# A change to a kernel

A Trainium2 kernel in raw Bass for eight cores. Each change is traced through the code before it is run; then its result is given, and at the end why.

## The inputs

From the reference program:

~~~python
D_MODEL = 2048
BATCH = 1
SEQ = 2048
DEPTH = 1
CHUNK = 64
N_META = 16
D_MIX = D_MODEL
HEAD_DIM = 64
D_ATTN = D_MIX // 2
N_HEADS = D_ATTN // HEAD_DIM
N_KV_HEADS = max(1, N_HEADS // 8)
Q_PER_KV = N_HEADS // N_KV_HEADS
D_KV = N_KV_HEADS * HEAD_DIM
WINDOW = 128
WINDOW_CHUNKS = WINDOW // CHUNK
D_POOL = D_MIX - D_ATTN
POOL_SIZES = (2, 4, 8, 16)
N_POOL_GROUPS = len(POOL_SIZES)
POOL_GROUP = D_POOL // N_POOL_GROUPS
D_IN = D_ATTN + 2 * D_KV + D_ATTN + 2 * D_POOL
ROPE_THETA = 10000.0
EPS = 1e-5
NEG = -1e30
kernel_name = "hybrid_swa_sink_pool_meta_block"
_drawn_inputs = setup_inputs
def setup_inputs(seed: int = 0) -> dict:
    key = jax.random.key(seed)
    ks = jax.random.split(key, 10)
    f32 = jnp.float32
    x = jax.random.normal(ks[0], (BATCH, SEQ, D_MODEL), f32)
    meta_tokens = jax.random.normal(ks[1], (N_META, D_MODEL), f32)
    norm_gain = 1.0 + 0.02 * jax.random.normal(ks[2], (DEPTH, D_MODEL), f32)
    w_in = jax.random.normal(ks[3], (DEPTH, D_MODEL, D_IN), f32) * D_MODEL ** -0.5
    attn_sinks = 0.5 * jax.random.normal(ks[4], (DEPTH, N_HEADS), f32)
    pool_w = jax.random.normal(ks[5], (DEPTH, N_POOL_GROUPS, POOL_GROUP, POOL_GROUP), f32) * POOL_GROUP ** -0.5
    pool_scale = 1.0 + 0.1 * jax.random.normal(ks[6], (DEPTH, D_POOL), f32)
    w_out = jax.random.normal(ks[7], (DEPTH, D_MIX, D_MODEL), f32) * D_MIX ** -0.5
    final_norm_gain = 1.0 + 0.02 * jax.random.normal(ks[8], (D_MODEL,), f32)
    return {"x": x, "meta_tokens": meta_tokens, "norm_gain": norm_gain, "w_in": w_in,
            "attn_sinks": attn_sinks, "pool_w": pool_w, "pool_scale": pool_scale,
            "w_out": w_out, "final_norm_gain": final_norm_gain}
def setup_inputs(seed=0):
    import zlib
    import numpy as np
    out = dict(_drawn_inputs(seed))
    spreads = {}
    factors = {'meta_tokens': 2.91, 'norm_gain': 5.422, 'attn_sinks': 8.0, 'final_norm_gain': 2.86}
    for name, (base, spread) in spreads.items():
        noise = np.random.default_rng([zlib.crc32(name.encode()), seed]).standard_normal(out[name].shape)
        drawn = base * np.exp(spread * noise) if base else spread * noise
        out[name] = __import__('jax').numpy.asarray(drawn.astype(out[name].dtype))
    for name, factor in factors.items():
        out[name] = (out[name] * factor).astype(out[name].dtype)
    return out
~~~

## The kernel

This version passes the check below. Parts that the changes do not touch are left out, as marked.

~~~python
from contextlib import ExitStack
import concourse.bass as bass
import numpy as np
from concourse import mybir
F32 = mybir.dt.float32
F32R = mybir.dt.float32r
ALU = mybir.AluOpType
ACT = mybir.ActivationFunctionType
AX_X = mybir.AxisListType.X
ts = bass.ts
CORES = 8
P = 128
D = 2048
KT = D // P
SEQ = 2048
TOK = SEQ // CORES
TILES = TOK // P
META = 16
CHUNK = 64
DH = 64
HALF = DH // 2
HEADS = 16
KVH = 2
PAIRS = HEADS // 2
PPK = PAIRS // KVH
BAND = 2 * CHUNK
KEYS = BAND + META
WINDOWS = TOK // CHUNK
D_ATTN = HEADS * DH
D_POOL = D - D_ATTN
GROUPS = 4
GROUP = D_POOL // GROUPS
HIST = 16
HALO = P
COLS = HALO + TOK
U0 = HALO - HIST
UCOLS = HIST + TOK
EPS = 1e-5
NEG = -1e30
BANK = 512
COL_Q, COL_K = 0, D_ATTN
COL_GA = D_ATTN + 2 * KVH * DH
COL_U = COL_GA + D_ATTN
COL_GP = COL_U + D_POOL
D_IN = COL_GP + D_POOL
UNIT = 1024
Q_UNITS = KT * BANK // UNIT
KV_COLS = 2 * KVH * DH
KV_UNITS = KT * KV_COLS // UNIT
U_TILES = D_POOL // P
U_UNITS = KT * P // UNIT
A_TILES = D_ATTN // P
GATES = D // P
OUTS = D // BANK
def _sequence():
    s = []
    for i in range(KV_UNITS):
        s += [("q", 0, 2 * i), ("q", 0, 2 * i + 1), ("kv", 0, i)]
    s += [("q", 1, i) for i in range(Q_UNITS)]
    s += [("gate", j, i) for j in range(A_TILES) for i in range(U_UNITS)]
    s += [("u", j, i) for j in range(U_TILES) for i in range(U_UNITS)]
    s += [("gate", j, i) for j in range(A_TILES, GATES) for i in range(U_UNITS)]
    s.insert(s.index(("u", 6, 1)), ("pw", 0, 0))
    s.insert(s.index(("gate", A_TILES + 3, 0)), ("pw", 1, 0))
    s += [("out", c, i) for c in range(OUTS) for i in range(Q_UNITS)]
    return s
SEQUENCE = _sequence()
UNITS = len(SEQUENCE)
AT = {u: n for n, u in enumerate(SEQUENCE)}
AT_Q1, AT_OUT = AT["q", 1, 0], AT["out", 0, 0]
PW_AT = [AT["pw", w, 0] for w in range(2)]
U_END = [AT["u", j, U_UNITS - 1] for j in range(U_TILES)]
GATE_END = [AT["gate", j, U_UNITS - 1] for j in range(GATES)]
FEATURES = [(kind, j) for kind, j, i in SEQUENCE if kind in ("u", "gate") and i == 0]
FEATURE_NO = {f: m for m, f in enumerate(FEATURES)}
OUT_END = [AT["out", c, Q_UNITS - 1] for c in range(OUTS)]
HALO_STEP = 4
HALO_STEPS = KT // HALO_STEP
RAW_RING, W_RING = 3, 4
EARLY_RING = 7
EARLY = 3 * EARLY_RING
EXTRA = 4
LAST_SLOTS = W_RING + EXTRA
def slot_of(n):
    if n < AT_OUT:
        return n % W_RING
    i = (n - AT_OUT) % LAST_SLOTS
    return (AT_OUT + i) % W_RING if i < W_RING else i
def freed_by(n):
    if n < AT_OUT + W_RING:
        return n - W_RING + 1
    if n < AT_OUT + LAST_SLOTS:
        return AT_OUT
    return n - LAST_SLOTS + 1
def raw_slot(n):
    return n % EARLY_RING if n < EARLY else n % RAW_RING
def raw_use(n):
    if n < EARLY:
        return n // EARLY_RING
    return EARLY // EARLY_RING + n // RAW_RING - EARLY // RAW_RING
def raw_freed_by(n):
    if n < EARLY:
        return n - EARLY_RING + 1
    if n < EARLY + RAW_RING:
        return EARLY - EARLY_RING + raw_slot(n) + 1
    return n - RAW_RING + 1
def _split_times():
    times, done = [], 2
    for n in range(UNITS):
        ahead = W_RING - 1
        if n >= AT_OUT:
            ahead = min(LAST_SLOTS - 1, W_RING - 1 + (n - AT_OUT) // 2)
        end = min(UNITS, n + ahead + 1)
        times.append(range(done, end))
        done = max(done, end)
    return times
SPLITS_AT = _split_times()
HALO_SQUARES_AT = [AT["kv", 0, g] + 1 for g in range(HALO_STEPS)]
SQUARES_AT = [6 + i for i in range(KT // 2)]
RSTD_AT = AT_Q1 + 2
RSTD_ROW_AT = AT_Q1 + 4
K_AT = AT_Q1 + 11
Q_AT = (AT_Q1 + 9, AT_Q1 + 15)
SCORES_AT = (30, 36, 44, 53)
PROBS_AT = {(c, v): SCORES_AT[c] + 5 + 3 * v for c in range(WINDOWS) for v in range(KVH)}
ATTEND_AT = {(c, v): SCORES_AT[c] + 8 + 3 * v for c in range(WINDOWS) for v in range(KVH)}
PV_AT = [max(ATTEND_AT[c, KVH - 1], GATE_END[A_TILES - 1] + 2) + 1 for c in range(WINDOWS)]
MIX_AT = [max(PV_AT[2 * t + 1], SCORES_AT[-1] + 8) + 1 for t in range(TILES)]
POOLED_AT = [U_END[j] + 3 for j in range(U_TILES)]
POOLED_HIGH_AT = [POOLED_AT[j] if j < 4 else max(POOLED_AT[j], PW_AT[0] + 1) for j in range(U_TILES)]
X_SUMS = KT // 2 - 1 + HALO_STEPS - 1
SUM_ORDER = (("own", 1), ("halo", 1), ("own", 2), ("own", 3), ("halo", 2), ("own", 4), ("own", 5), ("own", 6),
             ("halo", 3), ("own", 7))
H_AT = [UNITS // 4 + 4 * i for i in range(2 * TILES)]
LAST_PIECES = [(0, slice(0, BANK)), (1, slice(0, BANK // 2)), (1, slice(BANK // 2, BANK))]
LAST_BANKS = (0, 1, 4)
LAST_PIECE = [max(i for i, (s, _) in enumerate(LAST_PIECES) if s == t) for t in range(TILES)]
PARTS = OUTS + 1
F_SUM, F_BASE, F_MS, F_RSTD = range(PARTS, PARTS + 4)
FIRST = 2
FIRST_X_ACT = 2
WARM_UP = 4
N_CONST = 6
def build(nc, x_t, x_halo_t, x_own, weights, gain, sinks, pool_scale, fgain, rope_c, ident_c, mask_c, out):
    ctx = ExitStack()
    with ctx:
        def sb(name, shape, dt=F32, where=ctx):
            return where.enter_context(nc.sbuf_tensor(name, shape, dt))
        def sem(name):
            return ctx.enter_context(nc.semaphore(name))
        raw = sb("raw", [P, RAW_RING, UNIT])
        wh = sb("wh", [P, W_RING, UNIT], F32R)
        wl = sb("wl", [P, W_RING, UNIT], F32R)
        h = sb("h", [P, TILES, D])
        region = ExitStack()
        xw_h = sb("xw_h", [P, EXTRA, UNIT], F32R, region)
        xw_l = sb("xw_l", [P, EXTRA, UNIT], F32R, region)
        region.close()
        act = sb("act", [P, KT, 2, COLS], F32R)
        act_h, act_l = act[:, :, 0, :], act[:, :, 1, :]
        region = ExitStack()
        q_tok = sb("q_tok", [P, TILES, D_ATTN], where=region)
        before = ExitStack()
        xt = sb("xt", [P, KT, TOK], where=before)
        halo_t = sb("halo_t", [P, KT, HALO], where=before)
        before.close()
        qhl = sb("qhl", [P, TILES, HEADS // 2, 2, DH], F32R, region)
        q_t = sb("q_t", [P, TILES, 2, HEADS, CHUNK], F32R, region)
        region.close()
        mix_h = sb("mix_h", [P, KT, TOK], F32R)
        mix_l = sb("mix_l", [P, KT, TOK], F32R)
        region = ExitStack()
        sq = sb("sq", [P, 2, TOK], where=region)
        sq_sum = sb("sq_sum", [P, 2, TOK], where=region)
        halo_sum = sb("halo_sum", [P, HALO_STEP, HALO], where=region)
        ones = sb("ones", [P, 2], where=region)
        region.close()
        region = ExitStack()
        dif_h = sb("dif_h", [P, 4, TOK], F32R, region)
        dif_l = sb("dif_l", [P, 4, TOK], F32R, region)
        region.close()
        h_squares = sb("h_squares", [P, TILES, 2, BANK])
        gate = sb("gate", [P, 2, TOK])
        tanh = sb("tanh", [P, 2, TOK])
        region = ExitStack()
        kv_tok = sb("kv_tok", [P, 1 + TILES, KV_COLS], where=region)
        k_twice = sb("k_twice", [P, 1 + TILES, KVH, 2, DH], where=region)
        k_cos = sb("k_cos", [P, 1 + TILES, KVH * DH], where=region)
        k_sin = sb("k_sin", [P, 1 + TILES, KVH * DH], where=region)
        q_sin = sb("q_sin", [P, TILES, BANK], where=region)
        v_raw = sb("v_raw", [P, TILES, KVH * DH], where=region)
        rope = sb("rope", [P, 1 + TILES, 3 * HALF], where=region)
        rope_q = sb("rope_q", [P, TILES, 3 * HALF], where=region)
        region.close()
        mixed = sb("mixed", [P, KT, TOK])
        region = ExitStack()
        fg = sb("fg", [P, D], where=region)
        region.close()
        kwin_h = sb("kwin_h", [P, WINDOWS, KVH, KEYS], F32R)
        kwin_l = sb("kwin_l", [P, WINDOWS, KVH, KEYS], F32R)
        VCOLS = (2 * KVH + 1) * DH
        v_h = sb("v_h", [P, WINDOWS, VCOLS], F32R)
        v_l = sb("v_l", [P, WINDOWS, VCOLS], F32R)
        vm = sb("vm", [96, VCOLS], F32R)
        prob = sb("prob", [P, PAIRS, KEYS])
        p_h = sb("p_h", [P, PPK * P], F32R)
        p_l = sb("p_l", [P, PPK * P], F32R)
        pm = sb("pm", [96, PPK * P], F32R)
        rstd_row = sb("rstd_row", [P, UCOLS])
        u_buf = sb("u_buf", [P, 2, UCOLS])
        s_a = sb("s_a", [P, UCOLS])
        s_b = sb("s_b", [P, UCOLS])
        dif = sb("dif", [P, 2, TOK])
        ident = sb("ident", [P, P])
        ident_r = sb("ident_r", [P, P], F32R)
        gain_c = sb("gain_c", [P, KT])
        pscale = sb("pscale", [P, U_TILES])
        sink_c = sb("sink_c", [P, PAIRS])
        mask = sb("mask", [P, 1])
        stat = sb("stat", [P, 2, 7, PAIRS])
        nrm = sb("nrm", [P, 2, 1 + TILES])
        fin = sb("fin", [P, TILES, PARTS + 4])
        half_c = sb("half_c", [P, 1 + TILES])
        ps = ctx.enter_context(nc.psum_tensor("ps", [P, 8, BANK], F32))
        gain_in, const_in, zeroed, ident_ready, h_in = (
            sem("gain_in"), sem("const_in"), sem("zeroed"), sem("ident_ready"), sem("h_in"))
        x_first = [sem(f"x_first{k}") for k in range(2 * FIRST)]
        w_first = [sem(f"w_first{k}") for k in range(2 * FIRST)]
        x_in = [sem(f"x_in{i}") for i in range(KT // 2)]
        raw_in = [sem(f"raw_in{i}") for i in range(EARLY_RING)]
        w_high, w_low, unit_done, acc_done = sem("w_high"), sem("w_low"), sem("unit_done"), sem("acc_done")
        halo_in = [sem(f"halo_in{g}") for g in range(HALO_STEPS)]
        halo_hi, halo_lo, halo_sq = sem("halo_hi"), sem("halo_lo"), sem("halo_sq")
        half_high, half_low, x_hi, x_lo = sem("half_high"), sem("half_low"), sem("x_hi"), sem("x_lo")
        x_sums, x_ms, rstd_ready, rope_scaled = sem("x_sums"), sem("x_ms"), sem("rstd_ready"), sem("rope_scaled")
        x_sq_act, rstd_wide, rstd_tp, rstd_ev = sem("x_sq_act"), sem("rstd_wide"), sem("rstd_tp"), sem("rstd_ev")
        q_evac, q_chain, q_rot, q_hi, q_lo, q_tp, q_ev_a, q_ev_v = (
            sem("q_evac"), sem("q_chain"), sem("q_rot"), sem("q_hi"), sem("q_lo"), sem("q_tp"), sem("q_ev_a"),
            sem("q_ev_v"))
        kv_evac, k_chain, k_rot, k_tp, k_hi, k_lo = (
            sem("kv_evac"), sem("k_chain"), sem("k_rot"), sem("k_tp"), sem("k_hi"), sem("k_lo"))
        v_moved, v_hi, v_lo = sem("v_moved"), sem("v_hi"), sem("v_lo")
        f_evac, u_sum, dif_ready, dif_hi, dif_lo = (
            sem("f_evac"), sem("u_sum"), sem("dif_ready"), sem("dif_hi"), sem("dif_lo"))
        y_evac, g_halves = sem("y_evac"), sem("g_halves")
        s_done, s_chain, max_ready, exp_done, r_ready, p_norm = (
            sem("s_done"), sem("s_chain"), sem("max_ready"), sem("exp_done"), sem("r_ready"), sem("p_norm"))
        p_tp, pm_hi, pt_hi, pt_lo, pv_done, pv_evac = (
            sem("p_tp"), sem("pm_hi"), sem("pt_hi"), sem("pt_lo"), sem("pv_done"), sem("pv_evac"))
        g_tanh, g_silu, att_hi, att_lo, mix_f, mix_hi, mix_lo = (
            sem("g_tanh"), sem("g_silu"), sem("att_hi"), sem("att_lo"), sem("mix_f"), sem("mix_hi"), sem("mix_lo"))
        fg_in, h_sum, h_sq, h_gain = sem("fg_in"), sem("h_sum"), sem("h_sq"), sem("h_gain")
        f_sum, f_base, f_ms, f_r, out_a, out_v, stored = (
            sem("f_sum"), sem("f_base"), sem("f_ms"), sem("f_r"), sem("out_a"), sem("out_v"), sem("stored"))
        rstd_b = sq[:].rearrange("p s c -> p (s c)")[:, 0:COLS].rearrange("p (t c) -> p t c", c=P)
        def out_bank(c, t):
            return 2 * ((c + 1) % 2) + t
        def fin_at(t, i):
            return fin[:, t, i:i + 1]
        def heads(ap, n):
            return ap.rearrange("p (h d) -> p h d", h=n)
        early_raw = h[:].rearrange("p t (s c) -> p (t s) c", c=UNIT)
        def raw_buf(n):
            i = raw_slot(n)
            return raw[:, i, :] if i < RAW_RING else early_raw[:, i - RAW_RING, :]
        def split_slot(n, base, extra):
            s = slot_of(n)
            return base[:, s, :] if s < W_RING else extra[:, s - W_RING, :]
        def history(j):
            return 2 << (j // 2)
        def pool_tile_sums(j):
            return sum(i // 2 + 1 for i in range(j + 1))
        def v_blocks(ap):
            return ap[..., DH:VCOLS].rearrange("p w (v d) -> p w v d", v=KVH)[..., 0:DH]
        def pad_v(v, first):
            return v[:].rearrange("p (t c) d -> p t c d", c=2)[:, :, first, :]
        def meta_v(v, row):
            return v[row:row + META, DH:VCOLS].rearrange("p (v d) -> p v d", v=KVH)[:, :, 0:DH]
        def key_parts(kwin):
            by_chunk = kwin[:].rearrange("p (t c) v k -> p c v t k", c=2)
            for v in range(KVH):
                for c in range(2):
                    lo = CHUNK * (c + 1)
                    yield (by_chunk[:, c, v, :, 0:BAND],
                           ps[:, 6 + v, lo:lo + TILES * P].rearrange("p (t k) -> p t k", t=TILES))
            for v in range(KVH):
                yield kwin[:, :, v, BAND:KEYS], ps[:, 6 + v, 0:META].unsqueeze(1).broadcast_to([P, WINDOWS, META])
        block = ctx.enter_context(nc.Block())
        @block.sync
        def _(sp):
            def load(n):
                if n >= EARLY_RING:
                    sp.wait_ge(w_low, raw_freed_by(n))
                sp.dma_start(raw_buf(n), weights[n]).then_inc(raw_in[raw_slot(n)], 16)
            for n in range(FIRST):
                for half in range(2):
                    k, cols = 2 * n + half, ts(half, BANK)
                    sp.dma_start(raw_buf(n)[:, cols], weights[n, :, cols]).then_inc(w_first[k], 16)
                    if k >= FIRST_X_ACT:
                        sp.dma_start(xt[:, k, :], x_t[n, :, half, :]).then_inc(x_first[k], 16)
            for n in range(FIRST, AT_Q1):
                kind, _, i = SEQUENCE[n]
                if kind == "kv":
                    sp.dma_start(halo_t[:, ts(i, HALO_STEP), :], x_halo_t[i]).then_inc(halo_in[i], 16)
                else:
                    sp.dma_start(xt[:, 2 * i:2 * i + 2, :], x_t[i]).then_inc(x_in[i], 16)
                load(n)
            consts = [(ident[:], ident_c), (rope[:], rope_c), (mask[:], mask_c), (pscale[:], pool_scale)]
            consts += [(sink_c[CHUNK * a:CHUNK * (a + 1), :], sinks[a:a + 1, :].broadcast_to([CHUNK, PAIRS]))
                       for a in range(2)]
            for dst, src in consts:
                sp.dma_start(dst, src).then_inc(const_in, 16)
            for n in range(AT_Q1, UNITS):
                load(n)
                if n in H_AT:
                    t, half = divmod(H_AT.index(n), 2)
                    if t == 0 and half == 0:
                        sp.wait_ge(w_low, EARLY)
                    cols = ts(half, D // 2)
                    sp.dma_start(h[:, t, cols], x_own[t, :, cols]).then_inc(h_in, 16)
                if n == AT_OUT:
                    sp.wait_ge(s_done, WINDOWS)
                    sp.dma_start(fg[:], fgain.broadcast_to([P, D])).then_inc(fg_in, 16)
            for t in range(TILES):
                for i, (scaled, c) in enumerate(((out_v, 2), (out_a, 0), (out_v, 3), (out_a, 1))):
                    sp.wait_ge(scaled, 2 * t + i // 2 + 1)
                    sp.dma_start(out[ts(t, P), ts(c, BANK)], h[:, t, ts(c, BANK)]).then_inc(stored, 16)
            sp.wait_ge(stored, 16 * OUTS * TILES)
        @block.gpsimd
        def _(pool):
            nc.gpsimd.memset(half_c[:], -0.5).then_inc(zeroed, 1)
            nc.gpsimd.memset(s_a[:], 0.0).then_inc(zeroed, 1)
            nc.gpsimd.memset(ones[:], 1.0).then_inc(zeroed, 1)
            for done, (rows, i) in enumerate(SUM_ORDER):
# ... lines 335 to 366 left out
            def divide(c):
                pool.wait_ge(r_ready, c + 1)
                for v in range(KVH):
                    js = slice(PPK * v, PPK * (v + 1))
                    nc.gpsimd.tensor_tensor(
                        prob[:, js, :], prob[:, js, :],
                        stat[:, c % 2, 5, js].unsqueeze(2).broadcast_to([P, PPK, KEYS]), ALU.mult).then_inc(p_norm, 1)
            for n in range(UNITS):
                for c in range(WINDOWS):
                    if n == SCORES_AT[c] + 3:
# ... lines 377 to 391 left out
        def _(act):
            def copy(dst, src, scale=1.0):
                return nc.scalar.activation(dst, src, ACT.Copy, scale=scale)
# ... lines 395 to 414 left out
            def input_high(k):
                if k < 2 * FIRST:
                    act.wait_ge(x_first[k], 16)
                else:
                    act.wait_ge(x_in[k // 2], 16)
                copy(act_h[:, k, HALO:COLS], xt[:, k, :], gain_c[:, k:k + 1]).then_inc(x_hi, 1)
            def halo_high(g):
                act.wait_ge(halo_in[g], 16)
                for k in range(HALO_STEP * g, HALO_STEP * (g + 1)):
                    copy(act_h[:, k, 0:HALO], halo_t[:, k, :], gain_c[:, k:k + 1]).then_inc(halo_hi, 1)
            def halo_squares(g):
                act.wait_ge(halo_lo, HALO_STEP * (g + 1))
                here = halo_t[:, ts(g, HALO_STEP), :]
                nc.scalar.activation(here, here, ACT.Square).then_inc(halo_sq, 1)
            def squares(i):
                act.wait_ge(x_lo, 2 * i + 2)
                here = xt[:, 2 * i:2 * i + 2, :]
                nc.scalar.activation(here, here, ACT.Square).then_inc(x_sq_act, 1)
            def group_done(n, t, earlier):
                if t < TILES - 1:
                    act.wait_ge(acc_done, earlier + 1)
                else:
                    act.wait_ge(unit_done, n + 1)
            def queries(g):
                for t in range(TILES):
                    group_done(AT["q", g, Q_UNITS - 1], t, 0 if g == 0 else 3)
                    copy(q_tok[:, t, ts(g, BANK)], ps[:, t, :]).then_inc(q_evac, 1)
            def queries_high(g):
                act.wait_ge(q_rot, g + 1)
                if g > 0:
                    act.wait_ge(q_tp, TILES * g)
                copy(qhl[:, :, :, 0, :], q_tok[:, :, ts(g, BANK)].rearrange("p t (h d) -> p t h d", d=DH)
                     ).then_inc(q_hi, 1)
            def queries_t(g):
                for t in range(TILES):
                    act.wait_ge(q_tp, TILES * g + t + 1)
                    copy(q_t[:, t, :, 8 * g:8 * g + 4, :].rearrange("p x h c -> p h x c"),
                         ps[:, 2 + 2 * t, :].rearrange("p (h x c) -> p h x c", h=4, x=2)).then_inc(q_ev_a, 1)
            def keys_values():
                act.wait_ge(rstd_ready, 1)
                for t in range(1 + TILES):
                    if t < TILES:
                        act.wait_ge(acc_done, 2 + t)
                    else:
                        act.wait_ge(unit_done, AT_Q1)
                    copy(kv_tok[:, t, :], ps[:, 2 + t, 0:KV_COLS], nrm[:, 1, t:t + 1]).then_inc(kv_evac, 1)
            def values():
                act.wait_ge(kv_evac, 1 + TILES)
                v_tok = kv_tok[:, :, KVH * DH:KV_COLS]
                copy(v_raw[0:CHUNK, :, :], v_tok[CHUNK:P, 0:TILES, :]).then_inc(v_moved, 1)
                copy(v_raw[CHUNK:P, :, :], v_tok[0:CHUNK, 1:1 + TILES, :]).then_inc(v_moved, 1)
            def values_high():
                act.wait_ge(zeroed, 7)
                act.wait_ge(v_moved, 2)
                v_tok = kv_tok[:, :, KVH * DH:KV_COLS]
                copy(v_blocks(pad_v(v_h, 0)), v_raw[:].rearrange("p t (v d) -> p t v d", v=KVH)).then_inc(v_hi, 1)
                copy(v_blocks(pad_v(v_h, 1)), v_tok[:, 1:1 + TILES, :].rearrange("p t (v d) -> p t v d", v=KVH)
                     ).then_inc(v_hi, 1)
                for r in (0, 32):
                    copy(meta_v(vm, r), heads(v_tok[0:META, 0, :], KVH)).then_inc(v_hi, 1)
            def keys_high():
                act.wait_ge(k_tp, 1)
                for dst, src in key_parts(kwin_h):
                    last = copy(dst, src)
                last.then_inc(k_hi, 1)
            def pooled_high(j):
                act.wait_ge(dif_ready, j + 1)
                if j >= 4:
                    act.wait_ge(unit_done, PW_AT[0] + 1)
                copy(dif_h[:, j % 4, :], dif[:, j % 2, :]).then_inc(dif_hi, 1)
            def pooled_out(w):
                act.wait_ge(unit_done, PW_AT[w] + 1)
                act.wait_ge(const_in, 16 * N_CONST)
                for j in range(4 * w, 4 * w + 4):
                    copy(mixed[:, PAIRS + j, :], ps[:, 2 + (j // 2) % 2, ts(j % 2, TOK)], pscale[:, j:j + 1]
                         ).then_inc(y_evac, 1)
            def exponentials(c):
                st = stat[:, c % 2]
                act.wait_ge(max_ready, c + 1)
                if c > 0:
                    act.wait_ge(p_tp, KVH * c)
                for j in range(PAIRS):
                    nc.scalar.activation(prob[:, j, :], ps[:, 2 + j // 3, KEYS * (j % 3):KEYS * (j % 3 + 1)], ACT.Exp,
                                         scale=DH ** -0.5, bias=st[:, 1, j:j + 1], accum_out=st[:, 2, j:j + 1])
                nc.scalar.activation(st[:, 4, :], st[:, 3, :], ACT.Exp).then_inc(exp_done, 1)
            def probs_high(c, v):
                n = c * KVH + v
                act.wait_ge(p_tp, n + 1)
                if n > 0:
                    act.wait_ge(pv_done, n)
                copy(pm[0:META, :], ps[0:META, 6, :]).then_inc(pm_hi, 1)
                copy(p_h[:], ps[:, 5, :]).then_inc(pt_hi, 1)
                act.wait_ge(pm_hi, 2 * n + 1)
                copy(pm[64:64 + META, :], pm[0:META, :].bitcast(F32)).then_inc(pm_hi, 1)
            def gate_tanh(j):
                act.wait_ge(f_evac, FEATURE_NO["gate", j] + 1)
                if j >= 2:
                    act.wait_ge(g_silu, j - 1)
                src = mixed[:, j, :] if j < A_TILES else gate[:, j % 2, :]
                nc.scalar.activation(tanh[:, j % 2, :], src, ACT.Tanh, scale=0.5).then_inc(g_tanh, 1)
            def attention_high(t):
                act.wait_ge(s_done, WINDOWS)
                act.wait_ge(pv_evac, 2 * (t + 1))
                copy(mix_h[:, 0:PAIRS, ts(t, P)], mixed[:, 0:PAIRS, ts(t, P)]).then_inc(att_hi, 1)
            def pool_mix_high(j):
                act.wait_ge(s_done, WINDOWS)
                act.wait_ge(mix_f, j - A_TILES + 1)
                copy(mix_h[:, j, :], mixed[:, j, :]).then_inc(mix_hi, 1)
            def sum_squares(c, t):
                act.wait_ge(h_sum, TILES * c + t + 1)
                if c > 0:
                    act.wait_ge(h_sq, TILES * (c - 1) + t + 1)
                nc.scalar.activation(h_squares[:, t, 0, :], h[:, t, ts(c, BANK)], ACT.Square, accum_out=fin[:, t, c:c + 1]
                                     ).then_inc(h_sq, 1)
# ... lines 529 to 534 left out
            for n in range(FIRST):
                split(n)
            for n in range(UNITS):
                if n == AT_Q1 + Q_UNITS:
                    queries(1)
# ... lines 540 to 604 left out
        def _(dve):
            tt, tsc, stt = nc.vector.tensor_tensor, nc.vector.tensor_scalar, nc.vector.scalar_tensor_tensor
            def split(n):
                kind, a, i = SEQUENCE[n]
                if kind == "q" and a == 0:
                    input_low(2 * i)
                    input_low(2 * i + 1)
                if kind == "kv":
                    halo_low(i)
                dve.wait_ge(w_high, n + 1)
                tt(split_slot(n, wl, xw_l), raw_buf(n), split_slot(n, wh, xw_h).bitcast(F32), ALU.subtract
                   ).then_inc(w_low, 1)
            def input_low(k):
                dve.wait_ge(x_hi, k + 1)
                stt(act_l[:, k, HALO:COLS], xt[:, k, :], gain_c[:, k:k + 1], act_h[:, k, HALO:COLS].bitcast(F32), ALU.mult,
                    ALU.subtract).then_inc(x_lo, 1)
            def halo_low(g):
                for k in range(HALO_STEP * g, HALO_STEP * (g + 1)):
                    dve.wait_ge(halo_hi, k + 1)
                    stt(act_l[:, k, 0:HALO], halo_t[:, k, :], gain_c[:, k:k + 1], act_h[:, k, 0:HALO].bitcast(F32),
                        ALU.mult, ALU.subtract).then_inc(halo_lo, 1)
            def mean_squares():
                dve.wait_ge(x_sums, X_SUMS + 1)
                tsc(nrm[:, 0, :], ps[:, 6, 0:2 * (1 + TILES)].rearrange("p (t s) -> p t s", s=2)[:, :, 0], 1.0 / D, EPS,
                    ALU.mult, ALU.add).then_inc(x_ms, 1)
            def scale_rope():
                dve.wait_ge(const_in, 16 * N_CONST)
                dve.wait_ge(rstd_ready, 1)
                for t in range(TILES):
                    tsc(rope_q[:, t, :], rope[:, 1 + t, :], nrm[:, 1, 1 + t:2 + t], None, ALU.mult
                        ).then_inc(rope_scaled, 1)
# ... lines 636 to 641 left out
                def table(i, n):
                    return rope_q[:, :, ts(i, HALF)].unsqueeze(2).broadcast_to([P, TILES, n, HALF])
# ... lines 644 to 650 left out
            def queries_low(g):
                dve.wait_ge(q_hi, g + 1)
                tt(qhl[:, :, :, 1, :], q_tok[:, :, ts(g, BANK)].rearrange("p t (h d) -> p t h d", d=DH),
                   qhl[:, :, :, 0, :].bitcast(F32), ALU.subtract).then_inc(q_lo, 1)
            def queries_t(g):
                for t in range(TILES):
                    dve.wait_ge(q_tp, TILES * g + t + 1)
                    nc.vector.tensor_copy(q_t[:, t, :, 8 * g + 4:8 * g + 8, :].rearrange("p x h c -> p h x c"),
                                          ps[:, 3 + 2 * t, :].rearrange("p (h x c) -> p h x c", h=4, x=2)
                                          ).then_inc(q_ev_v, 1)
# ... lines 661 to 666 left out
                def table(i, m):
                    return rope[:, :, ts(i, HALF)].unsqueeze(2).broadcast_to([P, n, m, HALF])
# ... lines 669 to 677 left out
            def values_low():
                dve.wait_ge(v_hi, 4)
                v_tok = kv_tok[:, :, KVH * DH:KV_COLS]
                tt(v_blocks(pad_v(v_l, 0)), v_raw[:].rearrange("p t (v d) -> p t v d", v=KVH),
                   v_blocks(pad_v(v_h, 0)).bitcast(F32), ALU.subtract)
                tt(v_blocks(pad_v(v_l, 1)), v_tok[:, 1:1 + TILES, :].rearrange("p t (v d) -> p t v d", v=KVH),
                   v_blocks(pad_v(v_h, 1)).bitcast(F32), ALU.subtract).then_inc(v_lo, 1)
                tt(meta_v(vm, 64), heads(v_tok[0:META, 0, :], KVH), meta_v(vm, 0).bitcast(F32), ALU.subtract
                   ).then_inc(v_lo, 1)
            def keys_low():
                dve.wait_ge(k_hi, 1)
                for (dst, src), (high, _) in zip(key_parts(kwin_l), key_parts(kwin_h)):
                    last = tt(dst, src, high.bitcast(F32), ALU.subtract)
                last.then_inc(k_lo, 1)
# ... lines 692 to 710 left out
            def pooled(j):
                steps = j // 2 + 1
                dve.wait_ge(u_sum, pool_tile_sums(j))
                if j >= 2:
                    dve.wait_ge(dif_lo, j - 1)
                stt(dif[:, j % 2, :], (s_a, s_b)[(steps - 1) % 2][:, HIST:UCOLS], 1.0 / (1 << steps),
                    u_buf[:, j % 2, HIST:UCOLS], ALU.mult, ALU.subtract).then_inc(dif_ready, 1)
            def pooled_low(j):
                dve.wait_ge(dif_hi, j + 1)
                tt(dif_l[:, j % 4, :], dif[:, j % 2, :], dif_h[:, j % 4, :].bitcast(F32), ALU.subtract
                   ).then_inc(dif_lo, 1)
# ... lines 722 to 741 left out
            def sums(c):
                st = stat[:, c % 2]
                dve.wait_ge(exp_done, c + 1)
                tt(st[:, 2, :], st[:, 2, :], st[:, 4, :], ALU.add).then_inc(s_chain, 1)
                dve.wait_ge(s_chain, 3 * (c + 1) + 1)
                nc.vector.reciprocal(st[:, 5, :], st[:, 2, :]).then_inc(r_ready, 1)
            def probs_low(c, v):
                n = c * KVH + v
                dve.wait_ge(pm_hi, 2 * n + 1)
                tt(pm[32:32 + META, :], ps[0:META, 6, :], pm[0:META, :].bitcast(F32), ALU.subtract)
                dve.wait_ge(pt_hi, n + 1)
                tt(p_l[:], ps[:, 5, :], p_h[:].bitcast(F32), ALU.subtract).then_inc(pt_lo, 1)
            def silu(j):
                dve.wait_ge(g_tanh, j + 1)
                g = mixed[:, j, :] if j < A_TILES else gate[:, j % 2, :]
                stt(g, tanh[:, j % 2, :], 1.0, g, ALU.add, ALU.mult).then_inc(g_silu, 1)
                if j >= A_TILES:
                    dve.wait_ge(g_silu, j + 1)
                    dve.wait_ge(y_evac, j - A_TILES + 1)
                    m = mixed[:, j, :]
                    stt(m, m, 0.5, g, ALU.mult, ALU.mult).then_inc(mix_f, 1)
            def pool_mix_low(j):
                dve.wait_ge(mix_hi, j - A_TILES + 1)
                tt(mix_l[:, j, :], mixed[:, j, :], mix_h[:, j, :].bitcast(F32), ALU.subtract).then_inc(mix_lo, 1)
            def attended(c):
                dve.wait_ge(pv_done, KVH * (c + 1))
                dve.wait_ge(g_silu, A_TILES)
                m = mixed[:, 0:PAIRS, ts(c, CHUNK)]
                stt(m, heads(ps[:, 7, :], PAIRS), 0.5, m, ALU.mult, ALU.mult).then_inc(pv_evac, 1)
            def attention_low(t):
                dve.wait_ge(att_hi, t + 1)
                tt(mix_l[:, 0:PAIRS, ts(t, P)], mixed[:, 0:PAIRS, ts(t, P)], mix_h[:, 0:PAIRS, ts(t, P)].bitcast(F32),
                   ALU.subtract).then_inc(att_lo, 1)
            def residual(c, t):
                if t < TILES - 1:
                    dve.wait_ge(acc_done, 5 + c)
                else:
                    dve.wait_ge(unit_done, OUT_END[c] + 1)
                dve.wait_ge(h_in, 16 * 2 * TILES)
                cols = h[:, t, ts(c, BANK)]
                tt(cols, ps[:, out_bank(c, t), :], cols, ALU.add).then_inc(h_sum, 1)
            dve.wait_ge(gain_in, 16)
            for k in range(2 * FIRST):
# ... lines 785 to 789 left out
                input_low(k)
            for n in range(UNITS):
                for c in range(WINDOWS):
                    if n == SCORES_AT[c] + 1:
# ... lines 794 to 845 left out
            for i, (t, cols) in enumerate(LAST_PIECES):
# ... lines 847 to 849 left out
                else:
                    dve.wait_ge(unit_done, UNITS)
                mine = h[:, t, ts(c, BANK)][:, cols]
                tt(mine, ps[:, LAST_BANKS[i], cols], mine, ALU.add).then_inc(h_sum, 1)
# ... lines 854 to 873 left out
            def parts(out_ap, x_h, x_l, y_h, y_l, first, last):
                mm(out_ap, x_l, y_h, start=first, stop=False)
                mm(out_ap, x_h, y_h, start=False, stop=False)
                return mm(out_ap, x_h, y_l, start=False, stop=last)
            def unit(n, cols):
                return (split_slot(n, wh, xw_h).rearrange("p (k n) -> p k n", n=cols),
                        split_slot(n, wl, xw_l).rearrange("p (k n) -> p k n", n=cols))
            def token_tile(n, i, cols, bank, x_h, x_l, part=slice(None)):
                u_h, u_l = unit(n, cols)
                kn = UNIT // cols
                for kk in range(kn):
                    k = kn * i + kk
                    last = parts(ps[:, bank, 0:cols][:, part], x_h(k), x_l(k), u_h[:, kk, part], u_l[:, kk, part], k == 0,
                                 k == KT - 1)
                return last
            def token_unit(n, i, cols, banks, x_h, x_l, free):
                pe.wait_ge(w_low, n + 1)
                for t, bank in enumerate(banks):
                    if i == 0:
                        free(t)
                    last = token_tile(n, i, cols, bank, lambda k: x_h(k, t), lambda k: x_l(k, t))
                    if t == len(banks) - 1:
                        last.then_inc(unit_done, 1)
                    elif (i + 1) * UNIT == KT * cols:
                        last.then_inc(acc_done, 1)
            def own(a):
                return lambda k, t: a[:, k, HALO + P * t:HALO + P * (t + 1)]
            def every(a):
                return lambda k, t: a[:, k, ts(t, P)]
            def mixes(a):
                return lambda k, t: a[:, k, ts(t, P)]
# ... lines 905 to 919 left out
            def gate_parts(bank, k, w_h, w_l):
                mm(ps[:, bank, :], w_h, act[:, k, :, HALO:COLS], start=k == 0, stop=False)
                return mm(ps[:, bank, 0:TOK], w_l, act_h[:, k, HALO:COLS], start=False, stop=k == KT - 1)
# ... lines 923 to 940 left out
            def sums_of_squares():
                pe.wait_ge(zeroed, 3)
                pe.wait_ge(x_sums, X_SUMS)
                for s in range(HALO_STEP):
                    mm(ps[:, 6, 0:2], halo_sum[:, s, :], ones[:, 0:2], start=s == 0, stop=s == HALO_STEP - 1)
                for t in range(TILES):
                    for s in range(2):
                        last = mm(ps[:, 6, ts(1 + t, 2)], sq_sum[:, s, ts(t, P)], ones[:, 0:2], start=s == 0, stop=s == 1)
                last.then_inc(x_sums, 1)
            def pool_products(w):
                n = PW_AT[w]
                pe.wait_ge(w_low, n + 1)
                pe.wait_ge(dif_lo, 4 * (w + 1))
                pe.wait_ge(exp_done, sum(a < n for a in SCORES_AT))
                u_h, u_l = unit(n, GROUP)
                for j in range(4):
                    g, f = divmod(j, 2)
                    for k in range(2):
                        last = parts(ps[:, 2 + g, ts(f, TOK)], u_h[:, 2 * g + k, ts(f, P)], u_l[:, 2 * g + k, ts(f, P)],
                                     dif_h[:, 2 * g + k, :], dif_l[:, 2 * g + k, :], k == 0, k == 1)
                last.then_inc(unit_done, 1)
# ... lines 962 to 975 left out
            def keys():
                pe.wait_ge(k_rot, 1)
                pe.wait_ge(ident_ready, 1)
                for v in range(KVH):
                    for t in range(1 + TILES):
                        last = tp(ps[:, 6 + v, ts(t, P)], k_twice[:, t, v, :, :].rearrange("p s d -> p (s d)"), ident[:])
                last.then_inc(k_tp, 1)
# ... lines 983 to 996 left out
            def probs(c, v):
                n = c * KVH + v
                pe.wait_ge(p_norm, n + 1)
                if n > 0:
                    pe.wait_ge(pt_lo, n)
                    pe.wait_ge(pm_hi, 2 * n)
                for j in range(PPK):
                    tp(ps[:, 5, ts(j, P)], prob[:, PPK * v + j, 0:BAND], ident[:])
                for j in range(PPK):
                    last = tp(ps[0:META, 6, ts(j, P)], prob[:, PPK * v + j, BAND:KEYS], ident[:])
                last.then_inc(p_tp, 1)
# ... lines 1008 to 1019 left out
                    def half(p, rows=P):
                        return p[0:rows, :].rearrange("p (j a c) -> p j a c", a=2, c=CHUNK)[:, :, a, :]
# ... lines 1022 to 1047 left out
            def out_free(c, t):
                if c == 0:
                    pe.wait_ge(y_evac, U_TILES)
                elif c == 1:
                    pe.wait_ge(f_evac, len(FEATURES) - 1 + t)
                else:
                    pe.wait_ge(h_sum, TILES * (c - 2) + t + 1)
# ... lines 1055 to 1097 left out
def _rope_tables():
    inv = (1.0 / (np.float32(10000.0) ** (np.arange(HALF, dtype=np.float32) * np.float32(2.0 / DH)))).astype(np.float32)
    tables = []
    for core in range(CORES):
        own = META + TOK * core + np.arange(TOK)
        before = np.maximum(own[0] - CHUNK + np.arange(CHUNK), 0)
        halo = np.concatenate([np.arange(META), np.zeros(HALO - META - CHUNK, np.int64), before])
        ang = np.concatenate([halo, own]).astype(np.float32)[:, None] * inv[None, :]
        c, s = np.cos(ang).astype(np.float32), np.sin(ang).astype(np.float32)
        table = np.concatenate([c, -s, s], axis=1).reshape(1 + TILES, P, 3 * HALF)
        tables.append(np.ascontiguousarray(table.transpose(1, 0, 2)))
    return tables
# ... lines 1110 to 1129 left out
def kernel(x, meta_tokens, norm_gain, w_in, attn_sinks, pool_w, pool_scale, w_out, final_norm_gain):
# ... lines 1131 to 1145 left out
        before = [xs[TOK * core - CHUNK:TOK * core]] if core else [meta] * (CHUNK // META)
# ... lines 1147 to 1158 left out
    aps = [nc.dram_tensor(n, a.shape, mybir.dt.from_np(a.dtype), kind="ExternalInput").ap()
           for n, a in in_maps[0].items()]
    out = nc.dram_tensor("out", (TOK, D), F32, kind="ExternalOutput").ap()
# ... lines 1162 to 1165 left out
~~~

## The check

Each version is built for the chip and then run in the instruction-level simulator with its race detector on. The run must end, and the outputs must be finite and agree with the reference within bounds. A version can fail by a data race, a semaphore race, a deadlock, NaN or inf, wrong values, a read of memory that it has not written, or a refusal by the build. The simulator fills memory that was never written with NaN and refuses most reads of bytes that still belong to an earlier tile.

## Change 1, to the kernel above

~~~diff
--- before.py
+++ after.py
@@ -78,7 +78,7 @@
 HALO_STEPS = KT // HALO_STEP
 RAW_RING, W_RING = 3, 4
 EARLY_RING = 7
-EARLY = 3 * EARLY_RING
+EARLY = 8 * EARLY_RING
 EXTRA = 4
 LAST_SLOTS = W_RING + EXTRA
 def slot_of(n):
@@ -131,7 +131,7 @@
 X_SUMS = KT // 2 - 1 + HALO_STEPS - 1
 SUM_ORDER = (("own", 1), ("halo", 1), ("own", 2), ("own", 3), ("halo", 2), ("own", 4), ("own", 5), ("own", 6),
              ("halo", 3), ("own", 7))
-H_AT = [UNITS // 4 + 4 * i for i in range(2 * TILES)]
+H_AT = [EARLY + 2 + 4 * i for i in range(2 * TILES)]
 LAST_PIECES = [(0, slice(0, BANK)), (1, slice(0, BANK // 2)), (1, slice(BANK // 2, BANK))]
 LAST_BANKS = (0, 1, 4)
 LAST_PIECE = [max(i for i, (s, _) in enumerate(LAST_PIECES) if s == t) for t in range(TILES)]
~~~

### Trace

1. The diff, hunk by hunk.
 - `EARLY = 8 * EARLY_RING` changes 21 to 56. It is read by `raw_slot`, `raw_use`, `raw_freed_by` and by SP's `sp.wait_ge(w_low, EARLY)`. The buffers touched are `raw` (3 slots) and `h` (through `early_raw`); the semaphores are `raw_in[0..6]` and `w_low`.
 - `H_AT = [EARLY + 2 + 4 * i ...]` moves the four `x_own` loads from units 25, 29, 33, 37 to 58, 62, 66, 70. It touches `h` and `h_in`.

2. Constants. `Q_UNITS` = 8, `KV_UNITS` = 4, so `AT_Q1` = 12. Gates 0 to 7 take 16 units, u takes 16, the other gates 16 and pw 2, so `AT_OUT` = 12+8+16+16+16+2 = 70. The out part adds 32, so `UNITS` = 102. 56 is inside the range, and 70 is a valid load index, so all four `H_AT` entries are met.

3. Do the early slots fit in `h`? `early_raw` rearranges [128, 2, 2048] into four slots of 1024, and slots 3 to 6 map to its indices 0 to 3. The shapes are unchanged from before; only the time they are held grows.

4. Can the `x_own` load overwrite weights still in `h`? The last units in slots 3 to 6 are 52 to 55. Before its first load SP does `sp.wait_ge(w_low, EARLY)`, i.e. 56, which means that DVE's subtraction for unit 55 has completed. That subtraction follows `dve.wait_ge(w_high, n + 1)`, so ACT's read is done too. The later three loads follow on SP after that wait. `residual` waits `h_in` >= 16 * 2 * 2 = 64, and four loads give 64. The new times close on these lines.

5. Does the slot reuse count in `raw_freed_by` hold?
 - n = 7: 7-7+1 = 1, unit 0 read. n = 30: 24, unit 23, whose slot 2 equals 30 % 7. n = 55: 49, unit 48, slot 6.
 - n = 56: `raw_slot` = 56 % 3 = 2, and 56-7+2+1 = 52, so unit 51 (51 % 7 = 2) is done.
 - n = 57: slot 0, 50, unit 49 done. n = 58: slot 1, 51, unit 50 done.
 - n = 59: 57, unit 56 done; n = 60: 58, unit 57 done.
 The guard against overwriting is right, even though 56 is not a multiple of 3.

6. Does `raw_use` still number the uses of each slot? In the early part it is n // 7, so slots 0, 1 and 2 each have uses 0 to 7 (units 49, 50, 51 being the last). The next use of each should be 8. The code gives 8 + n // 3 - 56 // 3, where 56 // 3 = 18.
 - n = 56, slot 2: 8 + 18 - 18 = 8, right.
 - n = 57, slot 0: 8 + 19 - 18 = 9, one too many.
 - n = 58, slot 1: 8 + 19 - 18 = 9, one too many.
 - n = 59, slot 2: 9, right; n = 60, slot 0: 10, again one too many.
 With 21 the formula was exact: 21 // 3 = 7, and units 21, 22, 23 share that quotient, giving use 3 for all three. 56 falls in the middle of a triple.

7. What does the count do to the wait? ACT's `split`, where the raw data is awaited, is left out, so its exact wait is not visible. The increments are printed. Units 0 and 1 increment `w_first`, so slot 0's `raw_in[0]` gets 16 from units 7, 14, ..., 49 (112), then 57 (128). Unit 7 has use 1 and must be met at 16, so a count formed from `raw_use` for slot 0 asks for 16 * use. For unit 57 that is 144.

8. Can 144 come from a later load? The next load into slot 0 is n = 60, and SP first waits `w_low` >= 58. That is unit 57's low half on DVE, which needs `w_high` >= 58, which is ACT's copy for unit 57, held at 144. The cycle closes: ACT 57 waits for load 60, load 60 for DVE 57, DVE 57 for ACT 57. The Trainium skill says that a DMA's full completion adds 16, so load 57 alone cannot supply the difference.

9. Does anything fail before unit 57? Units 21 to 55 in `h` touch bytes that nothing else writes before the wait in step 4, and their use numbers n // 7 are exact. SP passes load 58 and load 59 (`w_low` >= 57), then stops at load 60. No earlier fault is seen, and no space changes.

10. Weighing. Data order over `raw` and `h` holds. The use number is wrong for slots 0 and 1 from unit 57 on, always too high, so the wait is too strict, not too weak: a stop on every schedule rather than a race. The one unseen point is the text of ACT's `split`, but `raw_use` has no other evident purpose. The forecast is a deadlock at unit 57.

Verdict before the run: it deadlocks (chance of passing: 4 in 100).

### Result

The version deadlocked.

~~~text
DeadlockException: Deadlock detected!
simulate(): machine quiescent with 12 timeline(s) still parked — deadlock:
  Core 0: DVE waits for ACT, ACT waits for SP, SP waits for DVE.
  Core 0: DVE is stuck at I-1503 (TensorTensor, kernel.py:615): w_high (Sem128) is 57 and must be >= 58. ACT I-832 (Activation, kernel.py:394) would add 1, but comes 1 instruction after I-831, where ACT is stuck; 44 more instructions would add to it.
  Core 0: ACT is stuck at I-831 (EventSemaphore, just before kernel.py:394): raw_in0 (Sem121) is 128 and must be >= 144. SP I-188 (DMACopy, kernel.py:294) would add 16, but SP is stuck at it; 13 more instructions would add to it.
  Core 0: SP is stuck at I-188 (DMACopy, kernel.py:294): w_low (Sem129) is 57 and must be >= 58. DVE I-1503 (TensorTensor, kernel.py:615) would add 1, but DVE is stuck at it; 44 more instructions would add to it.
  Core 0: PE is stuck at I-3206 (Ev
~~~

## Trying a fix

Steps 6 to 8 found this: `raw_use(57)` is 9 instead of 8, so ACT wants `raw_in0` >= 144 while the loads give 128. SP's load of unit 60 and DVE's subtraction for unit 57 both need `w_low` or `w_high` at 58, which closes the cycle.

~~~diff
--- before.py
+++ after.py
@@ -98,5 +98,5 @@
     if n < EARLY:
         return n // EARLY_RING
-    return EARLY // EARLY_RING + n // RAW_RING - EARLY // RAW_RING
+    return EARLY // EARLY_RING + (n - EARLY) // RAW_RING
 def raw_freed_by(n):
     if n < EARLY:
~~~

Counted from `EARLY`, units 56, 57 and 58 get use 8 and units 59, 60 and 61 use 9, whatever 56 % 3 is; unit 57 then waits for 128. The early counts, the guards in `raw_freed_by` and the space are unchanged. What remains is a second fault behind the first: the later `x_own` loads in `h`, which still come after `w_low` 56 and before the residual's `h_in` 64. That looks small. Chance of passing: 94 in 100.

The patched version passed the check.

The run confirms that with the count taken from `EARLY` the kernel ends with right outputs and no race; it was not run on a chip. The patch cures the fault: one line changes, no wait or ordering is added, and `EARLY` = 56 and the new `H_AT` both stay, so nothing is given up. The two hunks were run together only, so neither is proven alone.

## Why change 1 failed

`raw_use` has to go up by one each time a slot is filled again. Its old late form, a difference of two floor divisions, does so for an `EARLY` that is a multiple of `EARLY_RING` only when `EARLY` is a multiple of `RAW_RING` as well. The 21 before the change is both, which protected these lines. The rule comes from the code's arithmetic. A chip would hang too (not run), since these are the program's own semaphore waits in a closed cycle.

The trace in hindsight. The cause was the real one: steps 6 and 8 decided it, and both hold. Recounted, `AT_OUT` 70, the `raw_freed_by` values 52, 50, 51, 57 and 58, and the totals 112, 128 and 144 agree with the code. Step 7 inferred the threshold of 16 * use because ACT's `split` is left out; the message settles it. The first run stopped in the middle of the `x_own` loads, so step 4 was then only a reading of the code; the patched version ran past all four of them and passed, which agrees with steps 4 and 5.

To carry over. When the point at which a ring changes its depth is moved, recompute the use number of each slot for the first units past that point; a formula with two floor divisions may hold only if the point is a multiple of both depths.
